# Earlier head-norm squares for the last prompt tile in the gated-delta recurrence schedule, with per-chunk waits on the Scalar engine

A Trainium2 kernel in raw Bass, reviewed for correctness before it was run.

## The reference

~~~python
import math
import jax, jax.numpy as jnp
from jax import lax
import numpy as np
D_MODEL = 1024
BATCH = 1
SEQ = 512
DEPTH = 2
DEC_BATCH = 1
DEC_SEQ = 32
PAST_LEN = 512
CHUNK = 64
EPS = 1e-6
N_AB = (DEPTH + 1) // 2
N_C = DEPTH // 2
H_A = D_MODEL // 256
DK_A = 128
DV_A = 128
CONV_W = 4
A_QK = H_A * DK_A
A_V = H_A * DV_A
CONV_DIM = 2 * A_QK + A_V
H_B = D_MODEL // 256
HD_B = 128
B_W = H_B * HD_B
FOX_QBLK = 128
HQ_C = D_MODEL // 64
HKV_C = HQ_C // 4
G_C = HQ_C // HKV_C
HD_C = 64
WINDOW = 128
NB_C = WINDOW // CHUNK
H_X = 4
HD_X = 128
MEM_LEN = 256
D_FF = 4 * D_MODEL
AB_IN = CONV_DIM + A_V + 2 * H_A + 3 * B_W + H_B
AB_MIX = A_V + B_W
C_IN = (HQ_C + 2 * HKV_C) * HD_C
C_MIX = HQ_C * HD_C
kernel_name = 'hybrid_stream_gdn_fox_swa_step'
def rmsnorm(x, g):
    xf = x.astype(jnp.float32)
    y = xf * lax.rsqrt(jnp.mean(xf * xf, axis=-1, keepdims=True) + EPS)
    return (y * g.astype(jnp.float32)).astype(x.dtype)
def l2norm(x):
    return x * lax.rsqrt(jnp.sum(x * x, axis=-1, keepdims=True) + EPS)
def causal_conv_silu(u, prev, w):
    L = u.shape[1]
    full = jnp.concatenate([prev.astype(u.dtype), u], axis=1)
    out = full[:, 0:L] * w[0]
    for i in range(1, CONV_W):
        out = out + full[:, i:i + L] * w[i]
    return jax.nn.silu(out), full[:, L:]
def gated_delta_rule(q, k, v, g, beta, s0):
    B, L, H, DK = q.shape
    DV = v.shape[-1]
    C = min(CHUNK, L)
    N = L // C
    def chunks(a):
        return a.reshape(B, N, C, H, a.shape[-1]).transpose(1, 0, 3, 2, 4)
    q = chunks(q * DK ** -0.5)
    k = chunks(k)
    v = chunks(v)
    g = g.reshape(B, N, C, H).transpose(1, 0, 3, 2)
    beta = beta.reshape(B, N, C, H).transpose(1, 0, 3, 2)
    gc = jnp.cumsum(g, axis=-1)
    incl = jnp.tril(jnp.ones((C, C), bool))
    strict = jnp.tril(jnp.ones((C, C), bool), -1)
    decay = jnp.exp(jnp.where(incl, gc[..., :, None] - gc[..., None, :], -jnp.inf))
    kb = k * beta[..., None]
    lmat = jnp.where(strict, jnp.einsum('nbhik,nbhjk->nbhij', kb, k) * decay, 0.0)
    amat = lmat + jnp.eye(C, dtype=jnp.float32)
    rhs = jnp.concatenate([v * beta[..., None], kb * jnp.exp(gc)[..., None]], axis=-1)
    sol = lax.linalg.triangular_solve(amat, rhs, left_side=True, lower=True, unit_diagonal=True)
    u, w = sol[..., :DV], sol[..., DV:]
    attn = jnp.einsum('nbhik,nbhjk->nbhij', q, k) * decay
    def step(S, xs):
        qc, kc, uc, wc, gcc, ac = xs
        v_new = uc - jnp.einsum('bhck,bhkv->bhcv', wc, S)
        o = (jnp.einsum('bhck,bhkv->bhcv', qc * jnp.exp(gcc)[..., None], S)
             + jnp.einsum('bhij,bhjv->bhiv', ac, v_new))
        g_last = gcc[..., -1]
        S = (S * jnp.exp(g_last)[..., None, None]
             + jnp.einsum('bhck,bhcv->bhkv', kc * jnp.exp(g_last[..., None] - gcc)[..., None], v_new))
        return S, o
    S, o = lax.scan(step, s0, (q, k, u, w, gc, attn))
    o = o.transpose(1, 0, 3, 2, 4).reshape(B, L, H, DV)
    return o, S
def fox_attention(q, k, v, logf):
    B, Lq, H, D = q.shape
    Lk = k.shape[1]
    off = Lk - Lq
    F = jnp.cumsum(logf.astype(jnp.float32), axis=1).transpose(0, 2, 1)
    QB = min(FOX_QBLK, Lq)
    nb = Lq // QB
    kpos = jnp.arange(Lk)
    def block(i):
        start = i * QB
        qi = lax.dynamic_slice_in_dim(q, start, QB, axis=1)
        Fq = lax.dynamic_slice_in_dim(F, off + start, QB, axis=2)
        qpos = off + start + jnp.arange(QB)
        s = (jnp.einsum('bqhd,bkhd->bhqk', qi, k).astype(jnp.float32) * D ** -0.5
             + Fq[..., :, None] - F[..., None, :])
        s = jnp.where(kpos[None, :] <= qpos[:, None], s, -jnp.inf)
        p = jax.nn.softmax(s, axis=-1)
        return jnp.einsum('bhqk,bkhd->bqhd', p.astype(v.dtype), v)
    o = lax.map(block, jnp.arange(nb))
    return o.transpose(1, 0, 2, 3, 4).reshape(B, Lq, H, D)
def swa_attend(q, k, v, valid, sinks):
    Cq, KB = q.shape[2], k.shape[2]
    slopes = jnp.exp2(-8.0 * jnp.arange(1, HQ_C + 1, dtype=jnp.float32) / HQ_C).reshape(HKV_C, G_C)
    dist = jnp.abs(jnp.arange(Cq)[:, None] - jnp.arange(KB)[None, :] + WINDOW).astype(jnp.float32)
    s = jnp.einsum('bnqhgd,bnshd->bnhgqs', q, k).astype(jnp.float32) * HD_C ** -0.5
    s = s - slopes[:, :, None, None] * dist
    s = jnp.where(valid[:, None, None, None, :], s, -jnp.inf)
    sink = jnp.broadcast_to(sinks.astype(jnp.float32).reshape(HKV_C, G_C)[:, :, None, None], s.shape[:-1] + (1,))
    p = jax.nn.softmax(jnp.concatenate([s, sink], axis=-1), axis=-1)[..., :-1]
    return jnp.einsum('bnhgqs,bnshd->bnqhgd', p.astype(v.dtype), v)
def ab_mixer(h, conv_prev, s0, past_k, past_v, past_logf,
             w_in, conv_w, a_log, dt_bias, onorm_g, f_bias, w_out):
    B, L, _ = h.shape
    f32 = jnp.float32
    sizes = (CONV_DIM, A_V, H_A, H_A, B_W, B_W, B_W, H_B)
    idx = [sum(sizes[:j]) for j in range(1, len(sizes))]
    qkv_a, z_a, b_a, a_a, q_b, k_b, v_b, f_b = jnp.split(h @ w_in, idx, axis=-1)
    qkv_a, conv_new = causal_conv_silu(qkv_a, conv_prev, conv_w)
    qa, ka, va = jnp.split(qkv_a.astype(f32), [A_QK, 2 * A_QK], axis=-1)
    qa = l2norm(qa.reshape(B, L, H_A, DK_A))
    ka = l2norm(ka.reshape(B, L, H_A, DK_A))
    va = va.reshape(B, L, H_A, DV_A)
    beta = jax.nn.sigmoid(b_a.astype(f32))
    g = -jnp.exp(a_log.astype(f32)) * jax.nn.softplus(a_a.astype(f32) + dt_bias.astype(f32))
    oa, s_new = gated_delta_rule(qa, ka, va, g, beta, s0.astype(f32))
    oa = rmsnorm(oa, onorm_g) * jax.nn.silu(z_a.astype(f32).reshape(B, L, H_A, DV_A))
    oa = oa.reshape(B, L, A_V).astype(h.dtype)
    qb = q_b.reshape(B, L, H_B, HD_B)
    kb = k_b.reshape(B, L, H_B, HD_B)
    vb = v_b.reshape(B, L, H_B, HD_B)
    logf = jax.nn.log_sigmoid(f_b.astype(f32) + f_bias.astype(f32))
    if past_k is None:
        k_all, v_all, lf_all = kb, vb, logf
    else:
        k_all = jnp.concatenate([past_k.astype(kb.dtype), kb], axis=1)
        v_all = jnp.concatenate([past_v.astype(vb.dtype), vb], axis=1)
        lf_all = jnp.concatenate([past_logf.astype(f32), logf], axis=1)
    ob = fox_attention(qb, k_all, v_all, lf_all).reshape(B, L, B_W).astype(h.dtype)
    out = jnp.concatenate([oa, ob], axis=-1) @ w_out
    return out, s_new, conv_new, kb, vb, logf
def c_mixer(h, past_k, past_v, w_in, sinks, w_out):
    B, L, _ = h.shape
    q, k, v = jnp.split(h @ w_in, [HQ_C * HD_C, (HQ_C + HKV_C) * HD_C], axis=-1)
    q = q.reshape(B, L, HKV_C, G_C, HD_C)
    k = k.reshape(B, L, HKV_C, HD_C)
    v = v.reshape(B, L, HKV_C, HD_C)
    if past_k is None:
        N = L // CHUNK
        q_blk = q.reshape(B, N, CHUNK, HKV_C, G_C, HD_C)
        pad = ((0, 0), (WINDOW, 0), (0, 0), (0, 0))
        kc = jnp.pad(k, pad).reshape(B, N + NB_C, CHUNK, HKV_C, HD_C)
        vc = jnp.pad(v, pad).reshape(B, N + NB_C, CHUNK, HKV_C, HD_C)
        k_blk = jnp.concatenate([kc[:, j:j + N] for j in range(NB_C + 1)], axis=2)
        v_blk = jnp.concatenate([vc[:, j:j + N] for j in range(NB_C + 1)], axis=2)
        key_abs = jnp.arange(N)[:, None] * CHUNK - WINDOW + jnp.arange(WINDOW + CHUNK)[None, :]
        valid = key_abs >= 0
        new_k, new_v = k[:, -WINDOW:], v[:, -WINDOW:]
    else:
        q_blk = q[:, None]
        k_blk = jnp.concatenate([past_k.astype(k.dtype), k], axis=1)[:, None]
        v_blk = jnp.concatenate([past_v.astype(v.dtype), v], axis=1)[:, None]
        valid = jnp.ones((1, WINDOW + L), bool)
        new_k, new_v = k, v
    o = swa_attend(q_blk, k_blk, v_blk, valid, sinks).reshape(B, L, C_MIX)
    return o @ w_out, new_k, new_v
def mem_kv(mem, g, w_kv):
    B, M, _ = mem.shape
    mk, mv = jnp.split(rmsnorm(mem, g) @ w_kv, 2, axis=-1)
    return mk.reshape(B, M, H_X, HD_X), mv.reshape(B, M, H_X, HD_X)
def cross_attend(h, mk, mv, wq, wo):
    B, L, _ = h.shape
    q = (h @ wq).reshape(B, L, H_X, HD_X)
    s = jnp.einsum('blhd,bmhd->bhlm', q, mk.astype(q.dtype)).astype(jnp.float32) * HD_X ** -0.5
    p = jax.nn.softmax(s, axis=-1)
    o = jnp.einsum('bhlm,bmhd->blhd', p.astype(h.dtype), mv.astype(h.dtype))
    return o.reshape(B, L, H_X * HD_X) @ wo
def sq_relu_mlp(h, w_up, w_down):
    return jnp.square(jax.nn.relu(h @ w_up)) @ w_down
def setup_inputs(seed: int = 0) -> dict:
    key = jax.random.key(seed)
    ks = iter(jax.random.split(key, 48))
    f32 = jnp.float32
    def nrm(shape, scale=1.0):
        return scale * jax.random.normal(next(ks), shape, f32)
    def gain(shape):
        return 1.0 + 0.02 * jax.random.normal(next(ks), shape, f32)
    dt = jnp.exp(jax.random.uniform(next(ks), (N_AB, H_A), f32, math.log(1e-3), math.log(1e-1)))
    return {
        'x_prompt': nrm((BATCH, SEQ, D_MODEL)),
        'mem_prompt': nrm((BATCH, MEM_LEN, D_MODEL)),
        'x_sample': nrm((DEC_BATCH, DEC_SEQ, D_MODEL)),
        'state_gdn': nrm((N_AB, DEC_BATCH, H_A, DK_A, DV_A), 0.05),
        'state_gdn_conv': nrm((N_AB, DEC_BATCH, CONV_W - 1, CONV_DIM)),
        'cache_fox_k': nrm((N_AB, DEC_BATCH, PAST_LEN, H_B, HD_B)),
        'cache_fox_v': nrm((N_AB, DEC_BATCH, PAST_LEN, H_B, HD_B)),
        'cache_fox_logf': jax.nn.log_sigmoid(3.0 + nrm((N_AB, DEC_BATCH, PAST_LEN, H_B))),
        'cache_swa_k': nrm((N_C, DEC_BATCH, WINDOW, HKV_C, HD_C)),
        'cache_swa_v': nrm((N_C, DEC_BATCH, WINDOW, HKV_C, HD_C)),
        'cache_mem_k': nrm((DEPTH, DEC_BATCH, MEM_LEN, H_X, HD_X)),
        'cache_mem_v': nrm((DEPTH, DEC_BATCH, MEM_LEN, H_X, HD_X)),
        'g_mix': gain((DEPTH, D_MODEL)),
        'w_in_ab': nrm((N_AB, D_MODEL, AB_IN), D_MODEL ** -0.5),
        'conv_w_a': nrm((N_AB, CONV_W, CONV_DIM), CONV_W ** -0.5),
        'a_log_a': jnp.log(jax.random.uniform(next(ks), (N_AB, H_A), f32, 1.0, 16.0)),
        'dt_bias_a': dt + jnp.log(-jnp.expm1(-dt)),
        'onorm_g_a': gain((N_AB, DV_A)),
        'f_bias_b': 3.0 + nrm((N_AB, H_B), 0.5),
        'w_out_ab': nrm((N_AB, AB_MIX, D_MODEL), AB_MIX ** -0.5),
        'w_in_c': nrm((N_C, D_MODEL, C_IN), D_MODEL ** -0.5),
        'sinks_c': nrm((N_C, HQ_C), 0.5),
        'w_out_c': nrm((N_C, C_MIX, D_MODEL), C_MIX ** -0.5),
        'g_mem': gain((DEPTH, D_MODEL)),
        'w_xkv': nrm((DEPTH, D_MODEL, 2 * H_X * HD_X), D_MODEL ** -0.5),
        'g_cross': gain((DEPTH, D_MODEL)),
        'w_xq': nrm((DEPTH, D_MODEL, H_X * HD_X), D_MODEL ** -0.5),
        'w_xo': nrm((DEPTH, H_X * HD_X, D_MODEL), (H_X * HD_X) ** -0.5),
        'g_mlp': gain((DEPTH, D_MODEL)),
        'w_up': nrm((DEPTH, D_MODEL, D_FF), D_MODEL ** -0.5),
        'w_down': nrm((DEPTH, D_FF, D_MODEL), D_FF ** -0.5),
        'g_final': gain((D_MODEL,)),
    }
def reference(x_prompt, mem_prompt, x_sample, state_gdn, state_gdn_conv, cache_fox_k, cache_fox_v,
              cache_fox_logf, cache_swa_k, cache_swa_v, cache_mem_k, cache_mem_v,
              g_mix, w_in_ab, conv_w_a, a_log_a, dt_bias_a, onorm_g_a, f_bias_b, w_out_ab,
              w_in_c, sinks_c, w_out_c, g_mem, w_xkv, g_cross, w_xq, w_xo, g_mlp, w_up, w_down, g_final):
    xp, xs = x_prompt, x_sample
    Bp = xp.shape[0]
    p_s, p_c, p_fk, p_fv, p_fl, p_wk, p_wv, p_mk, p_mv = [], [], [], [], [], [], [], [], []
    s_s, s_c, s_fk, s_fv, s_fl, s_wk, s_wv = [], [], [], [], [], [], []
    for layer in range(DEPTH):
        i = layer // 2
        if layer % 2 == 0:
            wts = (w_in_ab[i], conv_w_a[i], a_log_a[i], dt_bias_a[i], onorm_g_a[i], f_bias_b[i], w_out_ab[i])
            conv0 = jnp.zeros((Bp, CONV_W - 1, CONV_DIM), xp.dtype)
            s0 = jnp.zeros((Bp, H_A, DK_A, DV_A), jnp.float32)
            o, st, cv, fk, fv, fl = ab_mixer(rmsnorm(xp, g_mix[layer]), conv0, s0, None, None, None, *wts)
            xp = xp + o
            p_s.append(st); p_c.append(cv); p_fk.append(fk); p_fv.append(fv); p_fl.append(fl)
            o, st, cv, fk, fv, fl = ab_mixer(rmsnorm(xs, g_mix[layer]), state_gdn_conv[i], state_gdn[i],
                                             cache_fox_k[i], cache_fox_v[i], cache_fox_logf[i], *wts)
            xs = xs + o
            s_s.append(st); s_c.append(cv); s_fk.append(fk); s_fv.append(fv); s_fl.append(fl)
        else:
            o, wk, wv = c_mixer(rmsnorm(xp, g_mix[layer]), None, None, w_in_c[i], sinks_c[i], w_out_c[i])
            xp = xp + o
            p_wk.append(wk); p_wv.append(wv)
            o, wk, wv = c_mixer(rmsnorm(xs, g_mix[layer]), cache_swa_k[i], cache_swa_v[i],
                                w_in_c[i], sinks_c[i], w_out_c[i])
            xs = xs + o
            s_wk.append(wk); s_wv.append(wv)
        mk, mv = mem_kv(mem_prompt, g_mem[layer], w_xkv[layer])
        p_mk.append(mk); p_mv.append(mv)
        xp = xp + cross_attend(rmsnorm(xp, g_cross[layer]), mk, mv, w_xq[layer], w_xo[layer])
        xs = xs + cross_attend(rmsnorm(xs, g_cross[layer]), cache_mem_k[layer], cache_mem_v[layer],
                               w_xq[layer], w_xo[layer])
        xp = xp + sq_relu_mlp(rmsnorm(xp, g_mlp[layer]), w_up[layer], w_down[layer])
        xs = xs + sq_relu_mlp(rmsnorm(xs, g_mlp[layer]), w_up[layer], w_down[layer])
    y_prompt = rmsnorm(xp, g_final)
    y_sample = rmsnorm(xs, g_final)
    return (y_prompt, y_sample,
            jnp.stack(p_s), jnp.stack(p_c), jnp.stack(p_fk), jnp.stack(p_fv), jnp.stack(p_fl),
            jnp.stack(p_wk), jnp.stack(p_wv), jnp.stack(p_mk), jnp.stack(p_mv),
            jnp.stack(s_s), jnp.stack(s_c), jnp.stack(s_fk), jnp.stack(s_fv), jnp.stack(s_fl),
            jnp.stack(s_wk), jnp.stack(s_wv))
_drawn_inputs = setup_inputs
def setup_inputs(seed=0):
    import zlib
    import numpy as np
    out = dict(_drawn_inputs(seed))
    spreads = {}
    factors = {'cache_fox_logf': 3.446,
     'onorm_g_a': 6.093,
     'sinks_c': 8.0,
     'g_mem': 2.886,
     'g_cross': 8.0,
     'g_final': 2.886}
    for name, (base, spread) in spreads.items():
        noise = np.random.default_rng([zlib.crc32(name.encode()), seed]).standard_normal(out[name].shape)
        drawn = base * np.exp(spread * noise) if base else spread * noise
        out[name] = __import__('jax').numpy.asarray(drawn.astype(out[name].dtype))
    for name, factor in factors.items():
        out[name] = (out[name] * factor).astype(out[name].dtype)
    return out
~~~

## The kernel before

This version passed the check below.

Parts that the change does not touch are left out, as marked.

~~~python
import concourse.bass as bass
from concourse import mybir
from contextlib import ExitStack
def build_program(nc, t):
    f32, f32r = mybir.dt.float32, mybir.dt.float32r
    ALU, ACT, AX = mybir.AluOpType, mybir.ActivationFunctionType, mybir.AxisListType
    D = t["x_prompt"].shape[2]
    NPT = t["x_prompt"].shape[1]
    NS = t["x_sample"].shape[1]
    N = NPT + NS
    HALF = N // 2
    KT = D // 128
    H = t["state_gdn"].shape[2]
    HD = 128
    NCONV = t["state_gdn_conv"].shape[3] // 128
    CW = t["conv_w_a"].shape[1]
    PAD = CW - 1
    PAST = t["cache_fox_k"].shape[2]
    WIN = t["cache_swa_k"].shape[2]
    HKV, HDC = t["cache_swa_k"].shape[3], t["cache_swa_k"].shape[4]
    HQ = t["sinks_c"].shape[1]
    MEM = t["mem_prompt"].shape[1]
    DFF = t["w_up"].shape[2]
    NB = DFF // D
    TT = NPT // 128
    NTOK = TT + 1
    EPS = 1e-6
    BIG = 1e30
    TOK = [(j, 128 * j, 128) for j in range(TT)] + [(TT, NPT, NS)]
    UPAD = PAD + NPT + PAD + NS
    GATES = 3 * H
    LIN = {}
# ... lines 33 to 39 left out
    DRAINED = {}
# ... lines 41 to 44 left out
    PANELS = p
    def last_tile(name):
        return DRAINED[name] + LIN[name][2] * LIN[name][3]
    PER_LAYER = (2 + NB) * KT
    NORM_BASE = [0, KT, 2 * KT, PER_LAYER, PER_LAYER + KT, PER_LAYER + 2 * KT, 2 * PER_LAYER]
    LATE_FIRST = [4, 5, 6, 7, 0, 1, 2, 3]
    RES = {"out0": 1, "xo0": 2, "out1": 4, "xo1": 5}
    FIRST_MASKS = 4
    CONV_LAG = H
    MASKS = 5 + 15 + 6 + 3 + 6 + 6 + 2 + 6 + 2 + 1 + 3
    GATE_LOGF = 6
    STORES_TOTAL = 2 + NTOK + 2 + 4
    ctx = ExitStack()
    with ctx:
        def sem(name):
            return ctx.enter_context(nc.semaphore(name))
# ... lines 61 to 82 left out
        sq_at = cursor[0]
        sq = place("sq", [128, 2, N])
        probs3 = place("probs3", [128, 3, N], at=acc_at)
        probs4 = place("probs4", [128, 4, N], at=acc_at - 4 * N)
# ... lines 87 to 94 left out
        LEVELS = [1, 2, 4, 8, 16, 32]
        constants_end = cursor[0]
        level = place("level", [128, len(LEVELS), 128])
        chunk_ident = place("chunk_ident", [128, 64])
        diag_mask = place("diag_mask", [128, 128])
# ... lines 100 to 102 left out
        NROW = 9 * KT + CW * NCONV + 1
# ... lines 104 to 109 left out
        nm = place("nm", [128, 3, 2])
        rs = place("rs", [128, 3, 2])
        rr = place("rr", [128, 3, 2])
        neg_sinks = place("neg_sinks", [128, HQ])
# ... lines 114 to 116 left out
        ARENA = cursor[0]
        peak = [ARENA]
        def arena(*parts):
            out, at = [], ARENA
            for part in parts:
                name, shape = part[0], part[1]
                dt = part[2] if len(part) > 2 else f32
                out.append(place(name, shape, dt, at=at))
                size = 4
# ... lines 126 to 179 left out
        BT = [delta_buf(f"BT{c}", [128, 2, H, 64 if c < 2 else NS]) for c in range(3)]
        dec = Xm
        AT = [delta_buf(f"AT{j}", [128, H, 64 if j < TT else NS]) for j in range(NTOK)]
# ... lines 183 to 195 left out
        S = delta_buf("S", [128, 4, H, 128])
# ... lines 197 to 200 left out
        y_split = place("y_split", [128, 2 * H, UPAD], f32r, at=ARENA)
        head_ss = rs[:, 0:2, :].rearrange("p a b -> p (a b)")
        head_rr = rr[:, 0:2, :].rearrange("p a b -> p (a b)")
        assert delta_end[0] <= gates_start, (delta_end[0], gates_start)
# ... lines 205 to 216 left out
        QW = 1 + 256
# ... lines 218 to 225 left out
        PTQ = [place("PTQ0", [128, 2, 512], at=ARENA + 4 * (8 + HKV) * N), place("PTQ1", [128, 2, 512], at=upper_at)]
# ... lines 227 to 229 left out
        bias_s = place("bias_s", [128, HKV, WIN + NS], at=constants_end)
        assert HKV * (WIN + NS) <= len(LEVELS) * 128
        (kvT, kv_n, q_x, kxT, PTX, stack_x) = arena(
            ("kvT", [128, KT, MEM]), ("kv_n", [128, 2, D]), ("q_x", [128, H, N]),
# ... lines 234 to 240 left out
        LP = ctx.enter_context(nc.psum_tensor("LP", [128, 4, 512], f32))
        MP = ctx.enter_context(nc.psum_tensor("MP", [128, 4, 512], f32))
        def column(row):
            return cols[:, row:row + 1]
        NORM_ROW = [0, 2, 4, 1, 3, 5, 6, 7, 8]
        def gain(norm, k):
            return column(NORM_ROW[norm] * KT + k)
        def conv_w(i, f):
            return column(9 * KT + i * NCONV + f)
        ONORM = 9 * KT + CW * NCONV
# ... lines 251 to 271 left out
        inv_pe, inv_act, inv_dve, inv_pool = [[sem(f"inv_{e}{c}") for c in range(3)]
                                              for e in ("pe", "act", "dve", "pool")]
        rec_pe, rec_act, rec_dve = sem("rec_pe"), sem("rec_act"), sem("rec_dve")
        sum_pe, sum_act, sum_dve = sem("sum_pe"), sem("sum_act"), sem("sum_dve")
        neg_ready = sem("neg_ready")
# ... lines 277 to 305 left out
        UNITS, GROUP = [], {}
        def group(name, units):
            GROUP[name] = (len(UNITS), len(units))
            UNITS.extend(units)
        def probs_of(u, columns):
            U = UNITS[u]
# ... lines 312 to 314 left out
        def unit(**kw):
            kw.setdefault("stack", 1)
            kw["G"], kw["nk"] = len(kw["q"]) // kw["stack"], sum(n for _, n in kw["keys"][0])
            return kw
        def fox_units():
            out = []
            for h in range(H):
                hd = slice(h * HD, (h + 1) * HD)
                for j, a, P in TOK[:TT]:
                    o = (slice(None), H + h, slice(a, a + P))
                    out.append(unit(kind="fox", P=P, q=[qb_f[:, h, a:a + P]], keys=[[(kb_f[:, h, 0:a + P], a + P)]],
                                    bias=nF[:, h, :], PT=PT0,
                                    v=[(128, [vb_n[:, c, hd]]) for c in range(j + 1)], D=HD, hi=xh[o], lo=xl[o]))
            heads = [slice(h * HD, (h + 1) * HD) for h in range(H)]
            o = (slice(None), slice(H, 2 * H), slice(NPT, N))
            out.insert(2, unit(kind="fox", P=H * NS, stack=H, q=[qb_f[:, h, NPT:N] for h in range(H)],
                               keys=[[(kpT[:, h, :], PAST), (kb_f[:, h, NPT:N], NS)] for h in range(H)],
                               bias=nF_s[:, :], PT=PT0,
                               v=[(128, [vp_n[:, c, hd] for hd in heads]) for c in range(PAST // 128)] + [
                                   (NS, [vb_n[0:NS, TT, hd] for hd in heads])], D=HD, hi=xh[o], lo=xl[o]))
            return out
        def cross_units():
            out = []
            for h in range(0, H, 2):
                for j, a, P in TOK[:TT]:
# ... lines 340 to 342 left out
                    out.append(unit(kind="cross", h=h, P=P, q=[q_x[:, g, a:a + P] for g in (h, h + 1)],
                                    keys=[[(kvT[:, g, :], MEM)] for g in (h, h + 1)], scale=1.0,
                                    PT=PTX, v=vv, D=HD, hi=xh[o], lo=xl[o]))
            o = (slice(None), slice(H, 2 * H), slice(NPT, N))
            out.insert(TT, unit(kind="cross", P=H * NS, stack=H, q=[q_x[:, g, NPT:N] for g in range(H)],
                                keys=[[(kxT[:, g, :], MEM)] for g in range(H)], scale=1.0, PT=PTX,
                                v=[(128, [vx_rows[:, c, g * HD:(g + 1) * HD] for g in range(H)])
                                   for c in range(MEM // 128)], D=HD, hi=xh[o], lo=xl[o]))
            return out
        group("fox", fox_units())
        group("cross0", cross_units())
        group("cross1", cross_units())
        QUADS = [(kv, j, a, P) for kv in range(HKV) for j, a, P in TOK]
# ... lines 356 to 362 left out
            return sum(j > 0 for _, j, _, _ in QUADS[:u])
        def stacks(u):
            return sum(U["stack"] > 1 for U in UNITS[:u])
        def score_bank(u, part):
            return (u % 2 if part == 0 else 2) if UNITS[u]["kind"] == "fox" else 2 * (u % 2) + part
        def out_bank(U, u):
            at = 128 if U["stack"] > 1 else 0
            bank = MP[0:U["D"], 2 + u % 2, at:at + U["P"] * U["G"]]
            groups = U["G"] * U["stack"]
            return bank.rearrange("p (g n) -> p g n", g=groups) if groups > 1 else bank
        SIZES = LEVELS[1:]
        STREAM = {0: 0, 1: 1, 2: 0, 3: 1, TT: 2}
        ROUND = {0: 0, 1: 0, 2: 1, 3: 1, TT: 0}
        WIDTH = {j: 64 if P == 128 else P for j, a, P in TOK}
        assert TT == 4 and NS <= 32
        def sizes_of(j):
            return [n for n in SIZES if 2 * n <= WIDTH[j]]
        def steps_of(j):
            sizes = sizes_of(j)
            pe = ["gram", "turns"]
            dve = ["lower", "gram"]
            for n in sizes:
                pe += [f"x{n}"] + ([f"dt{n}"] if n != sizes[-1] else []) + [f"dtt{n}"]
                dve += ([f"dt{n}"] if n != sizes[-1] else []) + [f"dtt{n}"]
            return pe + ["uw"], ["gram", "turns"] + [f"x{n}" for n in sizes] + ["uw"], dve
        INV_PE, INV_ACT, INV_DVE = zip(*[steps_of(j) for j in (0, 1, TT)])
        def count_of(steps, name, r):
            return r * len(steps) + steps.index(name) + 1
        CHUNKS = [(TT, 0)] + [(j, c) for j in range(TT) for c in range(2)]
        FIRST_TURNS = [(kind, j) for kind in ("k", "v", "g") for j in (0, 1, TT)] + [
            (kind, j) for kind in ("g", "k", "v") for j in (2, 3)]
        GROWS = [j for kind, j in FIRST_TURNS if kind == "g"]
        OUTS = [TT] + list(range(TT))
        def recurrence_order():
            def norm(name, j, h=0):
                return "norm", name, j, h
            behind = {}
            for j, n_ in zip(OUTS, OUTS[1:]):
                last = ("ws", n_ + 1, 0) if n_ + 1 < TT else ("o", n_, 1)
                for where, items in (((("ws", n_, 0)), [norm("sq", j, 0), norm("sq", j, 1)]),
                                     (("ds", n_, 0), [norm("sq", j, 2), norm("sq", j, 3)]),
                                     (("o", n_, 0), [norm("rs", j)]), (("ws", n_, 1), [norm("mul", j)]),
                                     (("ds", n_, 1), [("turn", "o", j), norm("hi", j)]), (last, [norm("lo", j)])):
                    behind.setdefault(where, []).extend(items)
            j = TT - 1
            behind["o", j, 1] += [norm("sq", j, h) for h in range(H)] + [norm("rs", j), norm("mul", j), ("turn", "o", j),
                                                                        norm("hi", j), norm("lo", j)]
            return [[("rec", name, j, c)] + behind.get((name, j, c), []) for j, c in CHUNKS for name in ("ws", "ds", "o")]
        def delta_order():
            out = []
            turns = [("turn",) + t for t in FIRST_TURNS]
            recs = recurrence_order()
            for r, tiles in enumerate(((0, 1, TT), (2, 3))):
                names = ["gram", "turns"] + [f"{w}{n}" for n in SIZES for w in ("x", "d")] + ["uw"]
                later = [x for x in recs if r and x[0][2] in (0, 1, TT)]
                for i, name in enumerate(names):
                    for j in tiles:
                        n = int(name[1:]) if name[0] in "xd" else 0
                        if n and n not in sizes_of(j):
                            continue
                        out.append(("inv", name, j))
                        if name == "uw" and j < TT:
                            out.append(("turn", "w", j))
                        if later and i:
                            out += later.pop(0)
                    if i < len(names) - 2 and turns and ROUND[turns[0][2]] == r:
                        out.append(turns.pop(0))
                for x in later:
                    out += x
            for x in recs:
                if x[0][2] in (2, 3):
                    out += x
            return out
        DELTA = delta_order()
        TURNS = [x[1:] for x in DELTA if x[0] == "turn"]
        assert len(set(TURNS)) == len(TURNS) == 4 * NTOK + TT
        SUMS = ((128, slice(0, TT), 0), (NS, slice(TT, NTOK), 4 * H * TT))
        sample_bank, w_bank, o_bank = MP[:, 3, :], MP[:, 1, 0:256], MP[:, 3, 0:256]
        def update_bank(h):
            at = 256 + 128 * (h % FLIPPED)
            return MP[:, 1 + h // FLIPPED, at:at + 128]
        def inv_bank(j, k):
            return LP[:, 2 * STREAM[j] + k, :] if j < TT else MP[:, 2 + k, :]
        def chunks_of(j):
            return [slice(c * WIDTH[j], (c + 1) * WIDTH[j]) for c in range(2 if j < TT else 1)]
        FLIPPED = H // 2
        SPREAD = [h + FLIPPED * i for h in range(FLIPPED) for i in range(2)]
        def flips(at):
            straight, turned_ = slice(at, at + FLIPPED), slice(at + FLIPPED, at + H)
            return [(gates[:, 0:TT, straight], gates_all[:, 0:TT, straight]),
                    (gates[0:64, 0:TT, turned_], gates_all[64:128, 0:TT, turned_]),
                    (gates[64:128, 0:TT, turned_], gates_all[0:64, 0:TT, turned_]),
                    (gates[:, TT, at:at + H], gates_all[:, TT, at:at + H])]
        def home(h, c):
            return c if h < FLIPPED else 1 - c
        def home_rows(j, h, c):
            return chunks_of(j)[home(h, c) if j < TT else c]
        def out_slot(j, h, c):
            return 2 * c + h % FLIPPED if j < TT else h
        def crossed(j):
            p = chunks_of(j)
            return list(zip(p, p[::-1]))
        MEM_PARTS = {4: (0, 1), 5: (2, 3, 4), 6: (5, 6, 7)}
        STORES = [0]
        PIECES = 4
        block = ctx.enter_context(nc.Block())
        IN_B = (2, 3, 4, 5, 0, 1)
# ... lines 470 to 481 left out
        def _(sp):
# ... lines 483 to 551 left out
            first_pair("out0")
            sp.wait_ge(rec_dve, 2 * len(CHUNKS))
            sp.dma_start(t["o_p_gdn_state"][0, 0].rearrange("h k v -> k h v"), S[:, 0, :, :]).then_inc(state_stored, 16)
            sp.dma_start(t["o_s_gdn_state"][0, 0].rearrange("h k v -> k h v"), S[:, 3, :, :]).then_inc(state_stored, 16)
# ... lines 556 to 584 left out
        def _(pool):
# ... lines 586 to 663 left out
            for what in DELTA:
                if what == ("inv", "uw", 0):
                    for j in (0, 1, TT):
                        pool.wait_ge(inv_pool[STREAM[j]], len(sizes_of(j)))
                    pool.wait_ge(fox_hi, 1)
                    for i in range(PIECES // 2, PIECES):
# ... lines 670 to 675 left out
                elif what[0] == "inv" and what[1][0] == "x" and int(what[1][1:]) < sizes_of(what[2])[-1]:
                    level_mask(what[2], SIZES.index(int(what[1][1:])) + 1)
            pool.wait_ge(w_hi, LIN["out0"][0] + 1)
            for i in range(PIECES // 2):
                part = slice(i * 2048 // PIECES, (i + 1) * 2048 // PIECES)
                pool.tensor_tensor(wl[0][:, part], stage[0][:, part], wh[0][:, part].bitcast(f32), ALU.subtract
                                   ).then_inc(w_lo, 2)
            pool.wait_ge(rec_pe, 3 * len(CHUNKS))
            low_parts(1, LIN["out0"][0] + 2)
            with pool.Fori(LIN["out0"][0] // 2 + 1, PANELS // 2) as i:
# ... lines 686 to 688 left out
        def _(pe):
            TOKENS = ((0, HALF), (HALF, N))
# ... lines 691 to 698 left out
            def pair(free, Pn, tpp, kt, halves, X, ready, after_first=None, order=None, between=None, halved=False):
                order, LAG = order or list(range(kt)), 5
                def wait_free(tile_n):
                    if free(tile_n) is not None:
# ... lines 703 to 733 left out
            def one_pair(name, i, X, ready=None, kt=KT, halves=TOKENS, after_first=None, order=None,
                         between=None, halved=False):
                p0, _, _, tpp = LIN[name]
                d0 = DRAINED[name] + 2 * tpp * i
                pair(lambda n_: (drained, d0 + n_ - 1) if not isinstance(d0, int) or d0 + n_ >= 2 else None,
                     p0 + 2 * i, tpp, kt, halves, X, ready, after_first, order, between, halved)
            def rest(name, X, kt=KT, halves=TOKENS):
# ... lines 741 to 758 left out
            XS = (rows_of(xh), rows_of(xl))
            CROSS_XS = (rows_of(xh, H), rows_of(xl, H))
# ... lines 761 to 765 left out
            def attention(name, also=lambda i: None):
                u0, count = GROUP[name]
                def scores(u):
                    U = UNITS[u]
# ... lines 770 to 783 left out
                def turn(u):
                    U = UNITS[u]
                    P, G_ = U["P"], U["G"]
# ... lines 787 to 801 left out
                def values(u):
                    U = UNITS[u]
# ... lines 804 to 827 left out
                def stack_turn(u):
                    U = UNITS[u]
# ... lines 830 to 985 left out
            def turn_in(kind, j):
# ... lines 987 to 990 left out
                for h in range(H):
# ... lines 992 to 998 left out
                    elif kind == "o":
                        if h == 0:
                            pe.wait_ge(norm_mul, OUTS.index(j) + 1)
                        to = 2 * (h % FLIPPED) + h // FLIPPED if j < TT else h
                        mm = pe.transpose(MP[:, 0, P * to:P * to + P], o_rows[j][0:P, h, :], ident[0:P, 0:P])
# ... lines 1004 to 1007 left out
            def inverse(name, j):
# ... lines 1009 to 1022 left out
                if name == "gram":
                    if r:
                        act_at("uw", r - 1)
                        pe.wait_ge(turn_used, TURNS.index(("w", j - 2)) + 1)
                    for p in parts:
                        m = chunk_mask[p, p].rearrange("p (o n) -> p o n", o=1).to_broadcast([C, H, C])
# ... lines 1029 to 1050 left out
                elif name[0] == "x":
                    k = sizes.index(int(name[1:]))
                    pe.wait_ge(inv_pool[s], r * len(sizes) + k + 1)
                    if k:
                        dve_at(f"dt{sizes[k - 1]}")
# ... lines 1056 to 1074 left out
                else:
                    dve_at(f"dtt{sizes[-1]}")
                    pe.wait_ge(turn_used, max(TURNS.index(("k", j)), TURNS.index(("v", j))) + 1)
                    for h, c in [(h, c) for h in range(H) for c in range(len(parts))]:
                        p, to = home_rows(j, h, c), 128 * out_slot(j, h, c)
# ... lines 1080 to 1083 left out
            def recurrence(name, j, c):
# ... lines 1085 to 1087 left out
                if name == "ws":
                    if c == 0:
                        pe.wait_ge(inv_act[STREAM[j]], count_of(INV_ACT[STREAM[j]], "uw", ROUND[j]))
                        pe.wait_ge(grow_used, GROWS.index(j) + 1)
                        if j < TT:
                            pe.wait_ge(turn_used, TURNS.index(("w", j)) + 1)
                    if q:
                        pe.wait_ge(rec_dve, 2 * q)
# ... lines 1096 to 1100 left out
                    if j < TT:
# ... lines 1102 to 1106 left out
                        mm.then_inc(rec_pe, 1)
                        pe.wait_ge(rec_act, q)
                        for h in SPREAD:
                            half, to = home(h, c), 128 * (h % FLIPPED)
# ... lines 1111 to 1133 left out
            def fox_part(slot, k):
                pe.wait_ge(fox_lo, k * PIECES // KT + 1 - PIECES // 2)
                if k == H:
                    pe.wait_ge(drained, DRAINED["out0"])
                    for s in STREAMS_OF[slot]:
                        pe.wait_ge(inv_act[s], count_of(INV_ACT[s], "uw", 1))
                        pe.wait_ge(turn_used, TURNS.index(("w", s + 2)) + 1)
                block(slot, 0, 128 * slot, k, k == H, False, KT, TOKENS, OUT0_XS)
            STREAMS_OF = {0: (0,), 1: (1,)}
            FOX_PARTS = {("ds", 2, 1): [(0, 4)], ("ws", 3, 0): [(0, 5)], ("ds", 3, 0): [(0, 6)], ("ws", 3, 1): [(0, 7)],
# ... lines 1144 to 1175 left out
            MS, HS = (rows_of(mh), rows_of(ml)), (rows_of(hh), rows_of(hl))
            def layer_end(l):
                if l == 0:
                    first_out0()
                    pe.wait_ge(rec_dve, 2 * len(CHUNKS))
                    pe.wait_ge(rec_act, len(CHUNKS))
                    pe.wait_ge(turn_used, len(TURNS))
                else:
                    one_pair("out1", 0, XS, lambda k: pe.wait_ge(quad_low, NTOK * (k // 2 + 1)))
# ... lines 1185 to 1219 left out
            def mlp_block(l, b, after_first):
                P_ = LIN[f"mlp{l}"][0] + 8 * b
# ... lines 1222 to 1239 left out
            def window_attention():
                def scores(u):
# ... lines 1242 to 1261 left out
                    mm.then_inc(quad_scored, 1)
                def turn(u):
                    kv, j, a, P = QUADS[u]
                    pe.wait_ge(quad_exp, u + 1)
# ... lines 1266 to 1282 left out
                def values(u):
# ... lines 1284 to 1302 left out
                    for c, (v, n_) in enumerate(parts):
                        for p in range(2):
                            mm = pe.matmul(MP[64 * p:64 * p + 64, 2 + u % 2, 0:2 * P], v,
                                           PTQ[u % 2][0:n_, c, 2 * P * p:2 * P * p + 2 * P],
                                           start=(c == 0), stop=(c == len(parts) - 1), skip_group_check=True)
                    mm.then_inc(quad_out, 1)
                def key_rows(j, out):
# ... lines 1310 to 1313 left out
                    return mm
                count = len(QUADS)
                done = DRAINED["in_c"]
                pe.wait_ge(swa_loaded, 32)
# ... lines 1318 to 1331 left out
                for i in range(count + 1):
                    if i < count:
                        turn(i)
                    if i >= 1:
                        values(i - 1)
# ... lines 1337 to 1359 left out
        def _(act):
# ... lines 1361 to 1376 left out
            def split_after(name, T):
                p0, t0, _, tpp = LIN[name]
                P_ = p0 + T // tpp
# ... lines 1380 to 1385 left out
            def square(n_, k):
                act.wait_ge(x_done, NORM_BASE[n_] + k + 1)
                if k >= 2:
                    act.wait_ge(sq_used, KT * n_ + k - 1)
                act.activation(sq[:, k % 2, :], x[:, k, :], ACT.Square).then_inc(sq_ready, 1)
            def high_part(n_, k):
                act.wait_ge(x_done, NORM_BASE[n_] + k + 1)
# ... lines 1393 to 1403 left out
            def attention(name, also=lambda i: None):
                u0, count = GROUP[name]
                def exps(u):
                    U = UNITS[u]
                    P, nk, s = U["P"], U["nk"], u % 2
                    act.wait_ge(nm_ready, u + 1)
                    for g in range(U["G"]):
                        at = slice(g * nk, (g + 1) * nk)
                        cross = U["kind"] == "cross"
                        inst = act.activation(probs_of(u, at), LP[0:P, 2 * s, at] if cross else probs_of(u, at),
                                              ACT.Exp, bias=nm[0:P, u % 3, g:g + 1], scale=1.0 if cross else -1.0,
                                              accum_out=rs[0:P, u % 3, g:g + 1])
                    inst.then_inc(ex_ready, 1)
                def pt(u):
                    U = UNITS[u]
# ... lines 1419 to 1423 left out
                    inst = act.copy(U["PT"][:, s, 0:full * w], MP[:, s, 0:full * w])
                    if full < len(U["v"]):
                        rows, at = U["v"][-1][0], full * w % 512
                        inst = act.copy(U["PT"][0:rows, s, full * w:full * w + w],
                                        MP[0:rows, (s + full * w // 512) % 2, at:at + w])
                    inst.then_inc(pt_ready, 1)
                def high(u):
                    U = UNITS[u]
                    act.wait_ge(o_ready, u + 1)
                    act.copy(U["hi"], out_bank(U, u)).then_inc(oh_ready, 1)
                lag = 2 + extra_lag(name)
                for i in range(count + lag + 1):
# ... lines 1436 to 1452 left out
            for name in ("g_mix", "g_cross", "g_mlp", "g_final", "g_mem"):
                g = t[name]
                rows_ = KT * (g.shape[0] if len(g.shape) > 1 else 1)
                src = g.rearrange("l (k p) -> (l k) p", p=128) if len(g.shape) > 1 else g.rearrange(
                    "(k p) -> k p", p=128)
                act.dma_start(par_rows[row:row + rows_, :], src).then_inc(par_loaded, 16)
# ... lines 1459 to 1488 left out
            def conv_row(f):
                act.wait_ge(conv_dve, CW * (f + 1))
                if f % H < FLIPPED:
                    act.activation(ua[:, f, 0:NPT], conv_sum[:, f % 2, 0:NPT], ACT.Silu)
                else:
# ... lines 1494 to 1524 left out
            for T in range(NCONV):
# ... lines 1526 to 1553 left out
                if T == 4:
# ... lines 1555 to 1557 left out
                    R = NCONV * PAD
# ... lines 1559 to 1594 left out
            for P, part, at in SUMS:
# ... lines 1596 to 1602 left out
                else:
                    act.activation(eg[:, part, :, 0:FLIPPED].rearrange("p j c h -> p c j h"),
                                   sums(128, 2, 2)[:, :, :, 0:FLIPPED], ACT.Exp)
                    for c in range(2):
                        act.activation(eg[:, part, c, FLIPPED:H], sums(128, 3 - c, 1)[:, 0, :, FLIPPED:H], ACT.Exp)
            inst.then_inc(sum_act, 1)
            act.wait_ge(sum_act, 1)
            def turn_in(kind, j):
                _, a, P = TOK[j]
                use = TURNS.index((kind, j))
                if kind in ("k", "o"):
                    return
# ... lines 1615 to 1620 left out
                    for c, bank in enumerate((inv_bank(j, 1), MP[:, 0, :])):
                        inst = act.copy(wq[j][:, :, 192 * c:192 * c + 64],
                                        bank[:, 0:H * 64].rearrange("p (h n) -> p h n", h=H))
                else:
                    m = GROWS.index(j)
                    if m >= 2:
                        act.wait_ge(grow_used, m - 1)
                    inst = act.activation(grow[:, m % 2, :, 0:P],
                                          MP[:, 0, 0:H * P].rearrange("p (h n) -> p h n", h=H), ACT.Exp)
                inst.then_inc(turn_used, 1)
            def inverse(name, j):
                _, a, P = TOK[j]
                s, r, C = STREAM[j], ROUND[j], WIDTH[j]
                b0, b1, w = inv_bank(j, 0), inv_bank(j, 1), H * C
                if name[0] == "d":
                    return
                act.wait_ge(inv_pe[s], count_of(INV_PE[s], name, r))
                def heads(bank, n_, rows_=P):
                    return bank[0:rows_, 0:H * n_].rearrange("p (h n) -> p h n", h=H)
                if name == "gram":
                    inst = act.activation(dec[s][0:P, :, :], heads(b0, C), ACT.Exp)
                elif name == "turns":
                    inst = act.copy(Tm[s][0:P, :, :], heads(b1, C))
                elif name[0] == "x":
                    inst = act.copy(Xm[s][0:P, :, :], heads(b0, C))
                else:
                    if j == TT:
                        act.copy(wq[j][:, :, 0:P], heads(b1, P, 128))
                    inst = act.copy(um[j][0:P, :, :], heads(b0, 128))
                inst.then_inc(inv_act[s], 1)
            def recurrence(name, j, c):
                _, a, P = TOK[j]
                if name == "o":
                    q = CHUNKS.index((j, c))
                    act.wait_ge(rec_pe, 3 * q + 3)
                    if j < TT:
                        act.copy(o_rows[j][:, 2 * c:2 * c + 2, :],
                                 o_bank.rearrange("p (s n) -> p s n", s=2)).then_inc(rec_act, 1)
                    else:
                        act.copy(o_rows[j][0:NS, :, :], sample_bank[NS:2 * NS, :].rearrange("p (h n) -> p h n", h=H)
                                 ).then_inc(rec_act, 1)
            def norm(name, j, h):
                _, a, P = TOK[j]
                n_ = OUTS.index(j)
                if name == "sq":
                    if h == 0:
                        act.wait_ge(rec_act, CHUNKS.index((j, len(chunks_of(j)) - 1)) + 1)
                    inst = act.activation(kd[j][0:P, h, :], o_rows[j][0:P, h, :], ACT.Square,
                                          accum_out=head_ss[0:P, h:h + 1])
                    if h == H - 1:
                        inst.then_inc(norm_sq, 1)
                elif name == "rs":
                    act.wait_ge(norm_sq, n_ + 1)
                    act.activation(head_ss[0:P, :], head_ss[0:P, :], ACT.Ln, bias=eps_col[0:P, :], scale=1.0 / HD
                                   ).then_inc(norm_ln, 1)
                    act.wait_ge(norm_ln, n_ + 1)
                    if n_:
                        act.wait_ge(norm_mul, n_)
                    act.activation(head_rr[0:P, :], head_ss[0:P, :], ACT.Exp, scale=-0.5).then_inc(norm_rs, 1)
                elif name == "hi":
                    act.wait_ge(turn_used, TURNS.index(("o", j)) + 1)
                    act.copy(y_split[:, 0:H, a:a + P], z[:, :, a:a + P]).then_inc(head_hi, 1)
            for what in DELTA:
                if what == ("inv", "x16", 0):
                    act.wait_ge(w_loaded[0], 16 * (LIN["out0"][0] // 2 + 1))
                    act.copy(wh[0][:, 1024:2048], stage[0][:, 1024:2048]).then_inc(fox_hi, 1)
                if what == ("rec", "ws", 2, 0):
                    act.wait_ge(rec_pe, 1)
                    act.copy(wh[0][:, 0:1024], stage[0][:, 0:1024]).then_inc(w_hi, 1)
                if what == ("rec", "ws", 2, 1):
                    act.wait_ge(rec_pe, 3 * CHUNKS.index((1, 1)) + 1)
                    split(1, 16 * (LIN["out0"][0] // 2 + 1))
                if what == ("norm", "sq", TT - 1, 0):
                    act.nop().then_inc(arena_free, 1)
                {"inv": inverse, "turn": turn_in, "rec": recurrence, "norm": norm}[what[0]](*what[1:])
            def layer_end(l):
                act.wait_ge(stored, 16 * STORES[0])
                for T in range(KT):
                    if T % 2:
                        split_after(f"out{l}", T)
                    square(3 * l + 1, T)
                    if T == 1:
                        act.wait_ge(mem_loaded, 16 * (l + 1))
                        for c in range(MEM // 128):
                            step(act.activation(m_squares[:, :], m_rows[:, c, :], ACT.Square,
                                                accum_out=mem_ss[:, c:c + 1]))
                            settled()
                        step(act.activation(mem_rs[:, :], mem_ss[:, :], ACT.Ln, bias=eps_col[:, :], scale=1.0 / D))
                        settled()
                        act.activation(mem_rs[:, :], mem_rs[:, :], ACT.Exp, scale=-0.5).then_inc(mem_act, 1)
                    for k in MEM_PARTS.get(T, ()):
                        act.wait_ge(mem_pe, l + 1)
# ... lines 1713 to 1749 left out
            def mlp_block(l, b, last):
                p0, t0, _, _ = LIN[f"mlp{l}"]
                for i in range(4):
                    for m in range(2):
                        k = 2 * i + m
                        T = t0 + 16 * b + k
# ... lines 1756 to 1796 left out
            def window_attention():
# ... lines 1798 to 1821 left out
                def wide(u):
                    P = QUADS[u][3]
# ... lines 1824 to 1826 left out
                    act.copy(y_q[:, u % 2, 0:2 * P], MP[:, 2 + u % 2, 256:256 + 2 * P]).then_inc(quad_wide, 1)
                count = len(QUADS)
                for i in range(count + 3):
                    if 2 <= i < count + 2:
# ... lines 1831 to 1863 left out
        def _(dve):
# ... lines 1865 to 1873 left out
            def accumulate(n_, k):
                dve.wait_ge(sq_ready, KT * n_ + k + 1)
                if k:
                    dve.wait_ge(sq_used, KT * n_ + k)
                    dve.tensor_tensor(acc[:, :], acc[:, :], sq[:, k % 2, :], ALU.add).then_inc(sq_used, 1)
                else:
                    dve.tensor_copy(acc[:, :], sq[:, 0, :]).then_inc(sq_used, 1)
            def low_part(n_, i, k):
                dve.wait_ge(xh_ready, KT * n_ + i + 1)
# ... lines 1883 to 1896 left out
            def attention(name, also=lambda i: None):
                u0, count = GROUP[name]
                def scored(u):
                    U = UNITS[u]
# ... lines 1901 to 1928 left out
                def normed(u):
                    U = UNITS[u]
                    P, nk, s, G_ = U["P"], U["nk"], u % 2, U["G"]
                    dve.wait_ge(ex_ready, u + 1)
                    dve.reciprocal(rr[0:P, u % 3, 0:G_], rs[0:P, u % 3, 0:G_]).then_inc(rr_ready, 1)
                    yield
                    dve.wait_ge(rr_ready, u + 1)
# ... lines 1936 to 1939 left out
                def low(u):
                    U = UNITS[u]
                    dve.wait_ge(oh_ready, u + 1)
                    dve.tensor_tensor(U["lo"], out_bank(U, u), U["hi"].bitcast(f32), ALU.subtract
                                      ).then_inc(ol_ready, 1)
                lag = 2 + extra_lag(name)
# ... lines 1946 to 2036 left out
            def attention_masks():
# ... lines 2038 to 2040 left out
                for m, w in ((dist_p, 256), (dist_s, WIN + NS)):
                    P = m.shape[0]
# ... lines 2043 to 2082 left out
            def turn_in(kind, j):
# ... lines 2084 to 2104 left out
                elif kind == "g":
# ... lines 2106 to 2109 left out
                    C = P // 2 if j < TT else P
                    dve.tensor_tensor(wq[j][:, :, C:C + P], qT, grow[:, GROWS.index(j) % 2, :, 0:P], ALU.mult
                                      ).then_inc(grow_used, 1)
            def inverse(name, j):
# ... lines 2114 to 2131 left out
                elif name[0] == "d":
                    k = sizes.index(int(name[1:]))
                    names = [f"dt{sizes[k]}"] if k < len(sizes) - 1 else []
                    for step_ in names + [f"dtt{sizes[k]}"]:
# ... lines 2136 to 2139 left out
                        else:
                            T_ = Tm[s][0:P, :, :]
# ... lines 2142 to 2144 left out
            def recurrence(name, j, c):
# ... lines 2146 to 2157 left out
                elif name == "ds":
# ... lines 2159 to 2163 left out
                    inst.then_inc(rec_dve, 1)
            def norm(name, j, h):
                _, a, P = TOK[j]
                n_ = OUTS.index(j)
# ... lines 2168 to 2283 left out
            def window_attention():
# ... lines 2285 to 2313 left out
                def scaled(u):
                    P = QUADS[u][3]
# ... lines 2316 to 2361 left out
def kernel(**inputs):
# ... lines 2363 to 2368 left out
    for name, value in inputs.items():
        a = _np.ascontiguousarray(value)
        arrays[f"in_{name}"] = a
        t[name] = nc.dram_tensor(f"in_{name}", a.shape, _mybir.dt.from_np(a.dtype), kind="ExternalInput").ap()
# ... lines 2373 to 2387 left out
    for name, shape in outs:
        t[f"o_{name}"] = nc.dram_tensor(f"o_{name}", shape, _mybir.dt.float32, kind="ExternalOutput").ap()
# ... lines 2390 to 2393 left out
~~~

## The change

The output norm of the last prompt tile used to start only after the final recurrence chunk, so all four sums of squares sat on the tail of the recurrence. Chunk 0 of a tile fills slots 0 and 1 of `o_rows[j]` and chunk 1 fills slots 2 and 3. The change therefore issues the first two squares behind `("o", 3, 0)` and leaves the other two behind `("o", 3, 1)`. The wait on `rec_act` becomes per chunk, so that each square waits only for the copy that produced its slot.

~~~diff
--- before.py
+++ after.py
@@ -404,10 +404,11 @@
                                      (("o", n_, 0), [norm("rs", j)]), (("ws", n_, 1), [norm("mul", j)]),
                                      (("ds", n_, 1), [("turn", "o", j), norm("hi", j)]), (last, [norm("lo", j)])):
                     behind.setdefault(where, []).extend(items)
             j = TT - 1
-            behind["o", j, 1] += [norm("sq", j, h) for h in range(H)] + [norm("rs", j), norm("mul", j), ("turn", "o", j),
-                                                                        norm("hi", j), norm("lo", j)]
+            behind["o", j, 0] += [norm("sq", j, 0), norm("sq", j, 1)]
+            behind["o", j, 1] += [norm("sq", j, 2), norm("sq", j, 3), norm("rs", j), norm("mul", j), ("turn", "o", j),
+                                  norm("hi", j), norm("lo", j)]
             return [[("rec", name, j, c)] + behind.get((name, j, c), []) for j, c in CHUNKS for name in ("ws", "ds", "o")]
         def delta_order():
             out = []
             turns = [("turn",) + t for t in FIRST_TURNS]
@@ -1662,10 +1663,10 @@
             def norm(name, j, h):
                 _, a, P = TOK[j]
                 n_ = OUTS.index(j)
                 if name == "sq":
-                    if h == 0:
-                        act.wait_ge(rec_act, CHUNKS.index((j, len(chunks_of(j)) - 1)) + 1)
+                    if j == TT or h % FLIPPED == 0:
+                        act.wait_ge(rec_act, CHUNKS.index((j, h // FLIPPED if j < TT else 0)) + 1)
                     inst = act.activation(kd[j][0:P, h, :], o_rows[j][0:P, h, :], ACT.Square,
                                           accum_out=head_ss[0:P, h:h + 1])
                     if h == H - 1:
                         inst.then_inc(norm_sq, 1)
~~~

## The check

The check is the build for the chip, then a run in the instruction-level simulator with its race detector on. The run must end, and the outputs must be finite and agree with the reference within bounds. The ways it can end:

A. it passes
B. a data race: two accesses to the same memory (SBUF, PSUM or DRAM) that nothing orders, a PSUM bank conflict among them
C. a semaphore race: a wait that different increments can meet, or an increment or clear that is not ordered with a wait and can change what the wait sees
D. deadlock or hang: instructions wait on each other for ever, whether the build finds the cycle, the simulator stops, or the run times out
E. NaN or inf turns up in an output or on the way
F. wrong values: finite, but they differ from the reference by more than the check allows
G. a read of memory that was never written or still holds another tile's data, or an access out of bounds
H. the build refuses the kernel: no space, an operand or instruction that the hardware rules do not allow, or a check of the builder such as low-precision accumulation
I. the chip stops the program with an error

## The review, before the run

**Input of the squares.** `recurrence("o")` on ACT copies `o_bank` into `o_rows[j][:, 2 * c:2 * c + 2, :]` over all 128 partitions and increments `rec_act`. With `TT = 4`, `CHUNKS.index((3, 0)) = 7` and `CHUNKS.index((3, 1)) = 8`. Squares 0 and 1 now wait for 8, squares 2 and 3 for 9. Slot `h` belongs to chunk `h // FLIPPED`, so the read of `o_rows` is covered. Square 1 relies on square 0's wait on the same engine. The sample tile waits for 1. All safe.

**Output of the squares: the place that deserves the least trust.** The activation's full-size result goes to `kd[j][0:P, h, :]`, a borrowed buffer. By its name and shape, `kd` holds the decayed key rows that the PE multiplies with `v_new` in step `ds`. The line that fills it is left out, so its layout must be inferred.
- `flips` keeps `gates` indexed by head, with the two 64-row halves exchanged for heads 2 and 3.
- `home_rows(j, h, c)` likewise selects a partition half per chunk.
- On that evidence `kd[3][:, h, :]` holds both chunks of head `h`, one per half. Only `um` and `o_rows` show the `out_slot` layout.

Under that layout `ds(3, 1)` still needs `kd[3][64:128, 0:2, :]`. The new order on ACT is copy `o(3,0)`, `rs(2)`, `sq(3,0)`, `sq(3,1)`, and only then the items of chunk 1. The squares write all 128 rows of heads 0 and 1.

The PE reaches `ds(3, 1)` through these waits:
- `pe.wait_ge(rec_dve, 2 * q)`, which is 16.
- `pe.wait_ge(rec_act, q)`, which is 8 and is met by the copy before the squares.
- Presumably the DVE's `v_new` count.

None of these follows a square. ACT's last relevant wait is `rec_pe >= 24`, which precedes `ws(3,1)` and `ds(3,1)`. Neither order is enforced, so an ACT write and a PE read of the same bytes are unordered. The Trainium skill's "Architecture — The Big Picture" says that engines run as independent streams synchronised only by semaphores.

The old wait for the last chunk protected `kd` too: `rec_act = 9` implied `rec_pe >= 27`, after `ds(3,1)`. If the squares land first, `o_p_gdn_state` for heads 0 and 1 is also wrong.

**Tiles 0 to 2 and the sample tile.** Their squares still follow the tile's last `o` copy in ACT program order, after its `rec_pe` wait. `kd[j]` is therefore dead there, and the weaker wait does no harm.

**`arena_free`.** `act.nop().then_inc(arena_free, 1)` is keyed to `("norm", "sq", TT - 1, 0)`, so it moved too. It now fires after `o(3,0)`, with a whole chunk still using delta buffers. Its waiter is not shown. If that waiter loads into this region without another wait, it is a second unordered write.

**`head_ss`.** `rs(2)` is ahead of `sq(3,0)` in the list. Its `Exp` reads `head_ss` before the squares overwrite columns 0 and 1, on one in-order engine, and `Ln`'s write is covered by `norm_ln`. `head_rr` is not touched by the squares. Probably safe.

**Counts.** `norm_sq` still rises once per tile, at `h == H - 1`. `rec_act`, `rec_pe` and `norm_rs` are unchanged. Both `behind` keys already exist when `+=` runs. No wait depends on something later in its own stream, so no deadlock is visible.

**Shapes and numerics.** Operands and instruction kinds are unchanged. Nothing new can be refused by the build or produce NaN.

The remaining doubt is whether `kd` uses the slot layout. Then chunk 1 would read only slots 2 and 3, and the move would be safe apart from `arena_free`.

A 10%, B 79%, C 2%, D 1%, E 1%, F 5%, G 1%, H 0.5%, I 0.5%.

Forecast: B.

## The result

The version failed with a data race.

~~~text
RaceCondition: Single-core race (core 0)
WRITE(rs_83) without proper synchronization with prior op READ(rs_83) which is Activation instruction #319, but this WRITE is only synchronized with Activation instructions through #318.
Prior Instruction I-15029 : ACT Activation wait:S[norm_mul]>=3 out=[dt.float32@rr_84_set:[[6, 128], [1, 4]]] in=[dt.float32@rs_83_set:[[6, 128], [1, 4]], 0, -0.5, 0] func=ActivationFunctionType.Exp  update:S[norm_rs]++1
Current Instruction I-15032 : ACT Activation wait:S[rec_act]>=8 out=[dt.float32@kd3_146_set:[[512, 128], [1, 128]], dt.float32@rs_83_set:[[6, 128], [1, 1]]] in=[dt.float32@ua_92_set+4784:[[6600, 128], [1, 128]], 0, 1, 0] func=ActivationFunctionType.Square 
~~~

## The repair

A later version passed the same check. Against the failing version:

~~~diff
--- before.py
+++ after.py
@@ -1658,21 +1658,24 @@
                         act.copy(o_rows[j][:, 2 * c:2 * c + 2, :],
                                  o_bank.rearrange("p (s n) -> p s n", s=2)).then_inc(rec_act, 1)
                     else:
                         act.copy(o_rows[j][0:NS, :, :], sample_bank[NS:2 * NS, :].rearrange("p (h n) -> p h n", h=H)
                                  ).then_inc(rec_act, 1)
             def norm(name, j, h):
                 _, a, P = TOK[j]
                 n_ = OUTS.index(j)
                 if name == "sq":
+                    if h == 0 and n_:
+                        act.wait_ge(norm_rs, n_)
                     if j == TT or h % FLIPPED == 0:
                         act.wait_ge(rec_act, CHUNKS.index((j, h // FLIPPED if j < TT else 0)) + 1)
-                    inst = act.activation(kd[j][0:P, h, :], o_rows[j][0:P, h, :], ACT.Square,
+                    unread = um[0] if j == TT - 1 else kd[j]
+                    inst = act.activation(unread[0:P, h, :], o_rows[j][0:P, h, :], ACT.Square,
                                           accum_out=head_ss[0:P, h:h + 1])
                     if h == H - 1:
                         inst.then_inc(norm_sq, 1)
                 elif name == "rs":
                     act.wait_ge(norm_sq, n_ + 1)
                     act.activation(head_ss[0:P, :], head_ss[0:P, :], ACT.Ln, bias=eps_col[0:P, :], scale=1.0 / HD
                                    ).then_inc(norm_ln, 1)
                     act.wait_ge(norm_ln, n_ + 1)
                     if n_:
@@ -1685,19 +1688,19 @@
                 if what == ("inv", "x16", 0):
                     act.wait_ge(w_loaded[0], 16 * (LIN["out0"][0] // 2 + 1))
                     act.copy(wh[0][:, 1024:2048], stage[0][:, 1024:2048]).then_inc(fox_hi, 1)
                 if what == ("rec", "ws", 2, 0):
                     act.wait_ge(rec_pe, 1)
                     act.copy(wh[0][:, 0:1024], stage[0][:, 0:1024]).then_inc(w_hi, 1)
                 if what == ("rec", "ws", 2, 1):
                     act.wait_ge(rec_pe, 3 * CHUNKS.index((1, 1)) + 1)
                     split(1, 16 * (LIN["out0"][0] // 2 + 1))
-                if what == ("norm", "sq", TT - 1, 0):
+                if what == ("norm", "sq", TT - 1, FLIPPED):
                     act.nop().then_inc(arena_free, 1)
                 {"inv": inverse, "turn": turn_in, "rec": recurrence, "norm": norm}[what[0]](*what[1:])
             def layer_end(l):
                 act.wait_ge(stored, 16 * STORES[0])
                 for T in range(KT):
                     if T % 2:
                         split_after(f"out{l}", T)
                     square(3 * l + 1, T)
                     if T == 1:
~~~

## Which parts matter

Each of these was run through the same check:

- only the part of the repair at lines 1667 to 1669 (from `if j == TT or h % FLIPPED == 0:`) of the failing version: failed with a data race ("RaceCondition: Single-core race (core 0) / WRITE(vx_rows_180) without proper synchronization with prior op READ(vnew_169) which is PE instruction #2743, but this WRITE is only synchronized with PE instructions through #2737. The current op is SDMA packets on HWDGE queue of SP (qSPDynamicHW) engines 0,1,2,3,4,5,6,7,8,9,10,11,12,13,14,15 (#34 on engine 0). / Prior Instruction I-4077 :  PE Matmult out=[dt.float32@MP_set+1536:[[2048, 64], [1, 128]]] in=[dt.float32@vnew_169_set:[[512, 64], [1, 128]], dt.float32@AT3_141_set+128:[[256, 64], [1, 64]]] start_tens")
- only the part of the repair at lines 1694 to 1694 (from `if what == ("norm", "sq", TT - 1, 0):`) of the failing version: failed with a data race, as before

## Why

**The fault.** `head_ss` is a view of `rs`, the buffer that the message calls `rs_83`. The two instructions named are both on ACT. The reader is `act.activation(head_rr[0:P, :], head_ss[0:P, :], ACT.Exp, scale=-0.5)`, and the writer is the Square with `accum_out=head_ss[0:P, h:h + 1]`.

`OUTS` is 4, 0, 1, 2, 3, so tile 2 has `n_ = 3`. Its Exp waits for `norm_mul` of 3, as the message prints. The Square waits for `rec_act` of 8, which is `CHUNKS.index((3, 0)) + 1`. It is the first moved square of tile 3.

The list behind `("o", 3, 0)` already held `rs` of tile 2. The change appends squares 0 and 1 to it. ACT therefore runs the copy for `(3, 0)`, then Ln, then Exp, then the Square.

The Square's only wait is met by the copy, which stands before Exp. ACT also waited on `norm_ln` for Ln, the instruction in front of Exp. That fits the message: synchronised through #318, while Exp is #319. No ACT line printed in the failing version waits for `norm_rs`, the count that Exp raises.

Before the change the squares stood behind `("o", 3, 1)` and waited for `rec_act` of 9. The copy that makes 9 comes after Exp on ACT, so the wait covered Exp as well. The move and the smaller count removed that cover together.

Tiles 0 to 2 got the smaller wait too. Their squares still come after the previous tile's `hi`, which waits on `turn_used` for the `o` turn. The PE makes that turn only after `norm_mul`, so those squares are probably still ordered behind the Exp. The lines that link `norm_mul` to `norm_rs` are left out.

**The repair.** `act.wait_ge(norm_rs, n_)` before square 0 removes the reported race. For tile 3 it asks for 4, and the fourth increment belongs to the Exp of tile 2. It is a real order, and it cannot hang, because that Exp precedes it in the same stream.

**A second fault.** `act.nop().then_inc(arena_free, 1)` was keyed to the first square of tile 3, so it moved forward with it. Applying lines 1667 to 1669 alone brought this out. A DMA write of `vx_rows` was not ordered after a PE matmul that reads `vnew` and `AT3` and writes at `MP` +1536, the start of `o_bank`.

At the early position ACT has waited only for `rec_pe` of 24, which leaves step `o` of the last chunk uncovered. Keying the nop to `FLIPPED` puts it after the copy for `(3, 1)`, whose wait is for 27. Applying that line alone failed with a data race as before, so both groups of lines are needed.

**Not settled.** The repair also sends tile 3's squares to `um[0]` instead of `kd[3]`. That suits a `kd[3]` that step `ds` of the last chunk still reads. No run separates this line from the `norm_rs` wait, and the `ds` lines are left out. A repair with the wait and the re-keyed nop but with `kd[3]` kept is not run.

## On a chip

For the reported pair no harm on a chip is shown: the Trainium skill's "PSUM — Partial Sum Buffer" calls ScalarE's queue strict FIFO, and no page measures a later write overtaking an earlier read on one engine. The early `arena_free` could do harm, since a load that lands in `vnew` before the PE has read it would give wrong outputs for the last tile. That second point rests on the code and on the run of lines 1667 to 1669 alone.

## The review in hindsight

The letter was right, but the race reported first was one the review had closed. It wrote: "Its `Exp` reads `head_ss` before the squares overwrite columns 0 and 1, on one in-order engine", and ended with "Probably safe." It assumed that issue order on ACT is enough.

Other lines of `norm` do not rely on that. Between Ln and Exp, both on ACT, it has `act.wait_ge(norm_ln, n_ + 1)`. The squares likewise wait on `rec_act`, which ACT's own copies raise. Asking which wait of the moved square covers Exp gives `rec_act` of 8, met by a copy before Exp, so none does.

The review had the right argument at hand: it noted that the old wait for 9 protected `kd` too, but did not apply this to `head_ss`. Its closing claim that with the slot layout the move "would be safe apart from `arena_free`" was therefore wrong.

The `arena_free` suspicion was right, and a run of part of the repair confirmed it. The `kd` suspicion, which it ranked first, agrees with the repair's use of `um[0]` but no run isolates it.

## What to carry to other kernels

When an instruction is moved earlier or its wait count is lowered, list everything the old wait ordered, including reads by earlier instructions on the same engine, and find a wait for each at the new place. In this run the race detector did not take program order on ACT as an order between a read and a later write, so check that some wait covers the last read before small shared scratch, such as an accumulator output, is written again. Check also every signal keyed to the moved step: a release such as `arena_free` moves with it and may fire before the last reader is done.
